# A change to a kernel

A Trainium2 kernel in Tile. Each change is traced through the code before it is run; then its result is given, and at the end why.

## The inputs

From the reference program:

~~~python
D_MODEL = 1024
BATCH = 1
SEQ = 256
DEPTH = 2
D_FF = 2816
RET_HEADS = 4
RET_QK_DIM = 128
RET_V_DIM = 128
RET_CHUNK = 128
MLA_HEADS = 8
MLA_NOPE = 64
MLA_ROPE = 32
MLA_V = 64
Q_LORA = 256
KV_LORA = 128
Q_BLOCK = 128
ROPE_THETA = 10000.0
EPS = 1e-6
RET_Q_W = RET_HEADS * RET_QK_DIM
RET_V_W = RET_HEADS * RET_V_DIM
IN_SPLITS = [RET_Q_W, RET_Q_W, RET_V_W, RET_V_W, Q_LORA, KV_LORA, MLA_ROPE]
IN_WIDTH = sum(IN_SPLITS)
IN_OFFSETS = list(np.cumsum(IN_SPLITS)[:-1])
MIX_WIDTH = RET_HEADS * RET_V_DIM + MLA_HEADS * MLA_V
kernel_name = "hybrid_retention_mla_macaron"
_drawn_inputs = setup_inputs
def setup_inputs(seed: int = 0) -> dict:
    key = jax.random.key(seed)
    ks = iter(jax.random.split(key, 32))
    L, D, F = DEPTH, D_MODEL, D_FF
    def w(shape, fan_in):
        return jax.random.normal(next(ks), shape, jnp.float32) * (fan_in ** -0.5)
    def gain(shape):
        return 1.0 + 0.02 * jax.random.normal(next(ks), shape, jnp.float32)
    x = jax.random.normal(next(ks), (BATCH, SEQ, D), jnp.float32)
    positions = jnp.broadcast_to(jnp.arange(SEQ, dtype=jnp.int32)[None], (BATCH, SEQ))
    return {
        "x": x,
        "positions": positions,
        "ffn1_norm": gain((L, D)),
        "ffn1_w_gate": w((L, D, F), D),
        "ffn1_w_up": w((L, D, F), D),
        "ffn1_w_down": w((L, F, D), F),
        "mix_norm": gain((L, D)),
        "w_in": w((L, D, IN_WIDTH), D),
        "ret_head_norm": gain((L, RET_HEADS, RET_V_DIM)),
        "q_lat_norm": gain((L, Q_LORA)),
        "w_uq": w((L, Q_LORA, MLA_HEADS * (MLA_NOPE + MLA_ROPE)), Q_LORA),
        "kv_lat_norm": gain((L, KV_LORA)),
        "w_ukv": w((L, KV_LORA, MLA_HEADS * (MLA_NOPE + MLA_V)), KV_LORA),
        "qn_nope": gain((L, MLA_NOPE)),
        "qn_rope": gain((L, MLA_ROPE)),
        "kn_nope": gain((L, MLA_NOPE)),
        "kn_rope": gain((L, MLA_ROPE)),
        "w_o": w((L, MIX_WIDTH, D), MIX_WIDTH),
        "ffn2_norm": gain((L, D)),
        "ffn2_w_gate": w((L, D, F), D),
        "ffn2_w_up": w((L, D, F), D),
        "ffn2_w_down": w((L, F, D), F),
    }
def setup_inputs(seed=0):
    import zlib
    import numpy as np
    out = dict(_drawn_inputs(seed))
    spreads = {}
    factors = {'ffn1_norm': 3.624,
     'ret_head_norm': 5.019,
     'q_lat_norm': 8.0,
     'kv_lat_norm': 8.0,
     'qn_nope': 8.0,
     'qn_rope': 8.0,
     'kn_nope': 8.0,
     'kn_rope': 8.0,
     'ffn2_norm': 5.107}
    for name, (base, spread) in spreads.items():
        noise = np.random.default_rng([zlib.crc32(name.encode()), seed]).standard_normal(out[name].shape)
        drawn = base * np.exp(spread * noise) if base else spread * noise
        out[name] = __import__('jax').numpy.asarray(drawn.astype(out[name].dtype))
    for name, factor in factors.items():
        out[name] = (out[name] * factor).astype(out[name].dtype)
    return out
~~~

## The kernel

This version passes the check below.

~~~python
import math
from contextlib import ExitStack
import numpy as np
import concourse.bacc as _bacc
import concourse.bass as bass
import concourse.tile as tile
from concourse import mybir
from concourse._compat import with_exitstack
from concourse.bass_utils import run_bass_kernel_spmd
from concourse.masks import make_identity
F32 = mybir.dt.float32
F32R = mybir.dt.float32r
I32 = mybir.dt.int32
AF = mybir.ActivationFunctionType
ALU = mybir.AluOpType
AX = mybir.AxisListType
P = 128
L = 2
D = 1024
KD = 8
S = 256
NT = 2
F = 2816
NF = 22
RH = 4
MH = 8
NOPE = 64
ROPE = 32
QK = NOPE + ROPE
EPS = 1e-6
SCALE = float(np.float32(QK) ** np.float32(-0.5))
NIF = 80
UW = 1024
RQ_SPLIT = [(0, 1, 2, 3), (4,), (5, 6, 7)]
RG_SPLIT = [(0, 1, 2, 3, 4), (5, 6, 7)]
C_MASK = 0
C_DEC = C_MASK + 384
C_INV = C_DEC + RH * 384
C_N3 = C_INV + NIF
C_N24 = C_N3 + 6
CW = C_N24 + 24
G_F1, G_MIX, G_F2, G_QL, G_KL, G_RH, G_QN, G_KN = 0, 8, 16, 24, 26, 27, 31, 32
GC = 33
GR = GC + 2 * ROPE
FFN_WIDTHS = [UW] * (2 * NF + NF)
WIDTHS = (FFN_WIDTHS + [2 * 416] * 4 + [UW] * 4 + [768] * 2 + [UW] + [UW] * 12 + [UW] * 8 + FFN_WIDTHS) * L
W_LAYER = sum(WIDTHS) // L
DN_ORDER = ([(d, k) for d in range(2) for k in range(NF - 2)] + [(d, k) for d in range(2) for k in (NF - 2, NF - 1)]
            + [(d, k) for d in range(2, KD) for k in range(NF)])
WO_ORDER = [(0, 0), (1, 0), (2, 0), (0, 1), (1, 1), (2, 1), (3, 0), (3, 1)]
def _short(v, bits):
    m, e = math.frexp(v)
    return math.ldexp(round(math.ldexp(m, bits)), e - bits)
@with_exitstack
def body(ctx: ExitStack, tc, xT_d, pos_d, cst_d, gn_d, w_d, out_d):
    nc = tc.nc
    const = ctx.enter_context(tc.tile_pool(name="const", bufs=1))
    wp = ctx.enter_context(tc.tile_pool(name="wp", bufs=3))
    xp = ctx.enter_context(tc.tile_pool(name="xp", bufs=1))
    hp = ctx.enter_context(tc.tile_pool(name="hp", bufs=1))
    tp = ctx.enter_context(tc.tile_pool(name="tp", bufs=2))
    ap = ctx.enter_context(tc.tile_pool(name="ap", bufs=1))
    sp = ctx.enter_context(tc.tile_pool(name="sp", bufs=2))
    mm2 = ctx.enter_context(tc.tile_pool(name="mm2", bufs=2, space=bass.MemoryType.PSUM))
    aux = ctx.enter_context(tc.tile_pool(name="aux", bufs=2, space=bass.MemoryType.PSUM))
    def ps2(name):
        return mm2.tile([P, 2, 512], F32, tag="mm2", name=name)
    def psS(name):
        return aux.tile([P, 512], F32, tag="sS", name=name)
    def ps1(name):
        return aux.tile([P, 512], F32, tag="aux", name=name)
    mm = nc.tensor.matmul
    tt = nc.vector.tensor_tensor
    stt = nc.vector.scalar_tensor_tensor
    ts = nc.vector.tensor_scalar
    act = nc.scalar.activation
    def split(h, lo, x, gain=None):
        if gain is None:
            act(out=h, in_=x, func=AF.Copy)
            tt(out=lo, in0=x, in1=h.bitcast(F32), op=ALU.subtract)
        else:
            act(out=h, in_=x, func=AF.Copy, scale=gain)
            stt(out=lo, in0=x, scalar=gain, in1=h.bitcast(F32), op0=ALU.mult, op1=ALU.subtract)
    units = []
    emitted = []
    off = [0]
    def add_unit(ncols, pieces=1, gains=None):
        units.append((off[0], ncols, pieces, gains))
        off[0] += ncols
        return len(units) - 1
    def emit_unit():
        o, n, pieces, gains = units[len(emitted)]
        i = len(emitted)
        assert n == WIDTHS[i]
        src = w_d[o * P:(o + n) * P].rearrange("(p c) -> p c", p=P)
        raw = wp.tile([P, UW], F32, tag="raw", name=f"raw{i}", bufs=4)
        hi = wp.tile([P, UW], F32R, tag="whi", name=f"whi{i}", bufs=7)
        lo = wp.tile([P, UW], F32R, tag="wlo", name=f"wlo{i}", bufs=7)
        step = n // pieces
        dstep = step if i < 4 else n
        for c in range(0, n, dstep):
            nc.sync.dma_start(out=raw[:, c:c + dstep], in_=src[:, c:c + dstep])
            if i == 0 and c == 0:
                nc.sync.dma_start(out=gn, in_=gn_d)
            if i < 2:
                xs = slice(UW * i + c, UW * i + c + dstep)
                nc.sync.dma_start(out=xt[:, xs], in_=xT_d[:, xs])
        segs = gains or [(c, step, None) for c in range(0, n, step)]
        for c, w, g in segs:
            split(hi[:, c:c + w], lo[:, c:c + w], raw[:, c:c + w], g)
        emitted.append((hi, lo))
    def get(i, ahead=2):
        while len(emitted) <= min(i + ahead, len(units) - 1):
            emit_unit()
        return emitted[i]
    xt = xp.tile([P, KD * S], F32, tag="x", name="x")
    x = [xt[:, d * S:(d + 1) * S] for d in range(KD)]
    gn = const.tile([P, L, GR], F32, name="gn")
    cst = const.tile([P, CW], F32, name="cst")
    posi = const.tile([P, NT], I32, name="posi")
    ident = const.tile([P, P], F32, name="ident")
    ones = const.tile([P, P], F32, name="ones")
    mhalf = const.tile([P, 8], F32, name="mhalf")
    plan = []
    for l in range(L):
        e = {}
        def ffn_units(first):
            gu = [add_unit(UW, 2 if first and f < 4 else 1) for f in range(2 * NF)]
            dn = [add_unit(UW) for _ in range(22)]
            return gu, dn
        e["f1"] = ffn_units(l == 0)
        e["ckq"] = [add_unit(2 * 416) for _ in range(4)]
        e["rq"] = [add_unit(UW) for _ in range(4)]
        gcol = lambda c: gn[:, l, c:c + 1]
        e["uq"] = [add_unit(768, 1, [(0, 768, gcol(G_QL + j))]) for j in range(2)]
        e["ukv"] = add_unit(1024, 1, [(0, 1024, gcol(G_KL))])
        for r in ("rg", "rk", "rv"):
            e[r] = [add_unit(UW) for _ in range(4)]
        hg = [(256 * j, 256, gcol(G_RH + j)) for j in range(RH)]
        e["wo"] = [add_unit(UW, 1, hg if half else None) for _, half in WO_ORDER]
        e["f2"] = ffn_units(False)
        plan.append(e)
    class Norm:
        pass
    def prep(d, st, gcol):
        xhl = hp.tile([P, 2, S], F32R, tag=f"xhl{d}", name=f"xhl{d}")
        split(xhl[:, 0], xhl[:, 1], x[d], gcol)
        st.xhl.append(xhl)
    def prep_sq(d, st, pool=False):
        sq = tp.tile([P, S], F32, tag="sq", name="sq", bufs=3)
        if pool:
            nc.gpsimd.tensor_tensor(out=sq, in0=x[d], in1=x[d], op=ALU.mult)
        else:
            act(out=sq, in_=x[d], func=AF.Square)
        if d == 0:
            st.acc = sq
        else:
            acc = tp.tile([P, S], F32, tag="acc", name="acc")
            (nc.gpsimd.tensor_tensor if pool else tt)(out=acc, in0=st.acc, in1=sq, op=ALU.add)
            st.acc = acc
    def new_norm():
        st = Norm()
        st.xhl = []
        return st
    def rsqrt(dst, src, k):
        if k <= 8:
            nc.gpsimd.tensor_tensor(out=dst, in0=src, in1=mhalf[:, :k], op=ALU.pow)
            return
        ts(out=dst.bitcast(I32), in0=src.bitcast(I32), scalar1=-0.5, scalar2=float(0x5F3759DF), op0=ALU.mult, op1=ALU.add)
        a = sp.tile([P, 48], F32, tag="nwa", name="nwa", bufs=1)[:, :k]
        b = sp.tile([P, 48], F32, tag="nwb", name="nwb", bufs=1)[:, :k]
        for _ in range(3):
            tt(out=a, in0=dst, in1=dst, op=ALU.mult)
            stt(out=b, in0=a, scalar=-0.5, in1=src, op0=ALU.mult, op1=ALU.mult)
            last = stt(out=dst, in0=b, scalar=1.5, in1=dst, op0=ALU.add, op1=ALU.mult)
        return last
    def rstd_of(st):
        ps = ps1("ss")
        for t in range(NT):
            tok = slice(t * P, (t + 1) * P)
            mm(out=ps[:, t:t + 1], lhsT=st.acc[:, tok], rhs=ones[:, 0:1], start=True, stop=True)
        ms = sp.tile([P, NT], F32, tag="ms", name="ms")
        ts(out=ms, in0=ps[:, :NT], scalar1=1.0 / D, scalar2=EPS, op0=ALU.mult, op1=ALU.add)
        st.ms = ms
    def rstd_rows(st):
        st.rstd = sp.tile([P, NT], F32, tag="rstd", name="rstd")
        rsqrt(st.rstd, st.ms, NT)
        st.dg = sp.tile([P, NT, P], F32, tag="dg", name="dg", bufs=1)
        for t in range(NT):
            ts(out=st.dg[:, t], in0=ident, scalar1=st.rstd[:, t:t + 1], scalar2=None, op0=ALU.mult)
    def rstd_bc(st):
        pb = ps1("rb")
        mm(out=pb[:, :S], lhsT=ones, rhs=st.dg.rearrange("p t c -> p (t c)"), start=True, stop=True)
        st.rbc = sp.tile([P, S], F32, tag="rbc", name="rbc", bufs=1)
        act(out=st.rbc, in_=pb[:, :S], func=AF.Copy)
    def block(ps, hi, lo, xhl, k, last):
        if k == 0:
            mm(out=ps, lhsT=hi, rhs=xhl.rearrange("p a s -> p (a s)"), start=True, stop=False)
            mm(out=ps[:, :S], lhsT=lo, rhs=xhl[:, 0], start=False, stop=False)
        else:
            mm(out=ps[:, :S], lhsT=lo, rhs=xhl[:, 0], start=False, stop=False)
            return mm(out=ps, lhsT=hi, rhs=xhl.rearrange("p a s -> p (a s)"), start=False, stop=last)
    def residual(d, ps, alpha):
        x1 = tp.tile([P, S], F32, tag="x1", name="x1")
        if alpha == 1.0:
            tt(out=x1, in0=ps[:, :S], in1=x[d], op=ALU.add)
            tt(out=x[d], in0=ps[:, S:], in1=x1, op=ALU.add)
        else:
            stt(out=x1, in0=ps[:, :S], scalar=alpha, in1=x[d], op0=ALU.mult, op1=ALU.add)
            stt(out=x[d], in0=ps[:, S:], scalar=alpha, in1=x1, op0=ALU.mult, op1=ALU.add)
    def ffn(st, gu, dn, nxt, gnext, first=False):
        h = []
        pgu = {}
        def gu_mm(f, ks=range(KD)):
            if f not in pgu:
                pgu[f] = ps2(f"gu{f}")
            ps = pgu[f]
            for k in ks:
                hi, lo = get(gu[2 * f + k // 4])
                for j in range(2):
                    c = slice((k % 4 * 2 + j) * P, (k % 4 * 2 + j + 1) * P)
                    m = block(ps[:, j], hi[:, c], lo[:, c], st.xhl[k], k, k == KD - 1)
            return m
        held = {}
        def gu_sum(f):
            ps = pgu.pop(f)
            a = tp.tile([P, 2, S], F32, tag="ga", name="ga")
            act(out=a, in_=ps[:, :, :S], func=AF.Copy)
            t = tp.tile([P, 2, S], F32, tag="gt", name="gt")
            tt(out=t, in0=ps[:, :, S:], in1=a, op=ALU.add)
            held[f] = t
        def gu_evict(f):
            if f not in held:
                gu_sum(f)
            t = held.pop(f)
            tt(out=t, in0=t, in1=st.rbc.unsqueeze(1).broadcast_to([P, 2, S]), op=ALU.mult)
            s = tp.tile([P, S], F32, tag="gs", name="gs")
            act(out=s, in_=t[:, 0], func=AF.Silu)
            hf = tp.tile([P, S], F32, tag="gh", name="gh")
            tt(out=hf, in0=s, in1=t[:, 1], op=ALU.mult)
            if f % 2 == 0:
                h.append(hp.tile([P, 2, 2, S], F32R, tag=f"h{f // 2}", name=f"h{f}"))
            hh = h[f // 2]
            split(hh[:, f % 2, 0], hh[:, f % 2, 1], hf)
        gu_mm(0)
        if first:
            m = gu_mm(1, range(6))
            with tc.issue_after(m.ins):
                rstd_of(st)
            rstd_rows(st)
            gu_mm(1, range(6, KD))
            gu_sum(0)
            m = gu_mm(2, range(3))
            with tc.issue_after(m.ins):
                rstd_bc(st)
            gu_evict(0)
            gu_evict(1)
            gu_mm(2, range(3, KD))
            gu_evict(2)
        else:
            rstd_of(st)
            rstd_rows(st)
            gu_mm(1, range(2))
            rstd_bc(st)
            gu_evict(0)
            gu_mm(1, range(2, KD))
            gu_evict(1)
        for f in range(3 if first else 2, NF):
            gu_mm(f)
            gu_evict(f)
        pss = {}
        for b, (d, k) in enumerate(DN_ORDER):
            if k == 0:
                pss[d] = (psS if d % 2 else ps1)(f"dn{d}")
            hi, lo = get(dn[b // 8])
            c = slice((b % 8) * P, (b % 8 + 1) * P)
            hk = h[k // 2][:, k % 2]
            if nxt is None and d == KD - 1:
                o = pss[d][:, :S]
                mm(out=o, lhsT=hi[:, c], rhs=hk[:, 0], start=(k == 0), stop=False)
                mm(out=o, lhsT=lo[:, c], rhs=hk[:, 0], start=False, stop=False)
                mm(out=o, lhsT=hi[:, c], rhs=hk[:, 1], start=False, stop=(k == NF - 1))
                if k == NF - 1:
                    stt(out=x[d], in0=o, scalar=0.5, in1=x[d], op0=ALU.mult, op1=ALU.add)
                    nc.sync.dma_start(out=out_d[d], in_=x[d])
                continue
            block(pss[d], hi[:, c], lo[:, c], hk, k, k == NF - 1)
            if k < NF - 1:
                continue
            residual(d, pss[d], 0.5)
            if nxt is not None:
                prep(d, nxt, gnext(d))
                prep_sq(d, nxt)
            else:
                nc.sync.dma_start(out=out_d[d], in_=x[d])
    def rope_tables():
        pf = const.tile([P, NT], F32, name="pf")
        nc.vector.tensor_copy(out=pf, in_=posi)
        two_pi = 2.0 * math.pi
        T1 = two_pi * 128.0
        a1 = _short(T1, 12)
        a2 = round((T1 - a1) * 2.0 ** 14) / 2.0 ** 14
        a3 = T1 - a1 - a2
        b1 = _short(two_pi, 12)
        b2 = two_pi - b1
        magic = 1.5 * 2.0 ** 23
        lim = 3.1415925
        cs = const.tile([P, 2, NT, NIF], F32, name="cs")
        ang = ap.tile([P, NT, NIF], F32, tag="rt0", name="ang")
        k1 = ap.tile([P, NT, NIF], F32, tag="rt1", name="k1")
        k2 = ap.tile([P, NT, NIF], F32, tag="rt2", name="k2")
        rr = ap.tile([P, 2, NT, NIF], F32, tag="rt3", name="rr")
        for t in range(NT):
            ts(out=ang[:, t], in0=cst[:, C_INV:C_INV + NIF], scalar1=pf[:, t:t + 1], scalar2=None, op0=ALU.mult)
        def rnd(k, src, period):
            ts(out=k, in0=src, scalar1=1.0 / period, scalar2=magic, op0=ALU.mult, op1=ALU.add)
            ts(out=k, in0=k, scalar1=magic, scalar2=None, op0=ALU.subtract)
        def sub(dst, k, c, src):
            stt(out=dst, in0=k, scalar=-c, in1=src, op0=ALU.mult, op1=ALU.add)
        rnd(k1, ang, T1)
        sub(ang, k1, a1, ang)
        sub(ang, k1, a2, ang)
        sub(k2, k1, a3, ang)
        rnd(k2, k2, two_pi)
        sub(ang, k2, b1, ang)
        sub(ang, k2, b2, ang)
        r = rr[:, 1]
        sub(r, k1, a3, ang)
        for edge, op, way in ((math.pi, ALU.is_gt, 1.0), (-math.pi, ALU.is_lt, -1.0)):
            ts(out=k1, in0=r, scalar1=edge, scalar2=None, op0=op)
            sub(r, k1, way * b1, r)
            sub(r, k1, way * b2, r)
        ts(out=r, in0=r, scalar1=lim, scalar2=-lim, op0=ALU.min, op1=ALU.max)
        stt(out=rr[:, 0], in0=r, scalar=-1.0, in1=r, op0=ALU.mult, op1=ALU.max)
        ts(out=rr[:, 0], in0=rr[:, 0], scalar1=-1.0, scalar2=math.pi / 2, op0=ALU.mult, op1=ALU.add)
        act(out=cs, in_=rr, func=AF.Sin)
        return cs
    def mix(l, st, e, cs, nxt, gnext):
        gcol = lambda c: gn[:, l, c:c + 1]
        def proj(us, width, ps, ks=range(KD), ahead=5):
            for k in ks:
                hi, lo = get(us[k // 2], ahead)
                c = slice((k % 2) * width, (k % 2 + 1) * width)
                for t in range(NT):
                    tok = slice(t * P, (t + 1) * P)
                    xh, xl = st.xhl[k][:, 0, tok], st.xhl[k][:, 1, tok]
                    o = ps[:, t, :width]
                    mm(out=o, lhsT=xh, rhs=hi[:, c], start=(k == 0), stop=False)
                    mm(out=o, lhsT=xh, rhs=lo[:, c], start=False, stop=False)
                    mm(out=o, lhsT=xl, rhs=hi[:, c], start=False, stop=(k == KD - 1))
            return ps
        pc = proj(e["ckq"], 416, ps2("ckq"))
        rstd_of(st)
        sv = sp.tile([P, 4, NT], F32, tag="sv", name="sv")
        ss = sp.tile([P, 3, NT], F32, tag="ss3", name="ss3")
        segs = ((0, 256), (256, 384), (384, 416))
        for t in range(NT):
            junk = tp.tile([P, 2 * S], F32, tag="ga", name="junk")
            for j, (a, b) in enumerate(segs):
                act(out=junk[:, a:b], in_=pc[:, t, a:b], func=AF.Square, accum_out=ss[:, j, t:t + 1])
        ts(out=sv[:, 0], in0=st.ms, scalar1=EPS, scalar2=None, op0=ALU.mult)
        tt(out=ss, in0=ss, in1=cst[:, C_N3:C_N3 + 6].rearrange("p (j t) -> p j t", t=NT), op=ALU.mult)
        tt(out=sv[:, 1:], in0=ss, in1=sv[:, 0:1].broadcast_to([P, 3, NT]), op=ALU.add)
        nc.vector.tensor_copy(out=sv[:, 0], in_=st.ms)
        rs = sp.tile([P, 4, NT], F32, tag="rs", name="rs")
        rsqrt(rs.rearrange("p j t -> p (j t)"), sv.rearrange("p j t -> p (j t)"), 8)
        rstd = rs[:, 0]
        ct = ap.tile([P, 3, NT, 64], F32, tag="ct", name="ct", bufs=1)
        for t in range(NT):
            r = rstd[:, t:t + 1]
            ts(out=ct[:, 0, t], in0=cs[:, 0, t, :64], scalar1=r, scalar2=None, op0=ALU.mult)
            ts(out=ct[:, 1, t], in0=cs[:, 1, t, :64], scalar1=r, scalar2=-1.0, op0=ALU.mult, op1=ALU.mult)
            ts(out=ct[:, 2, t], in0=cs[:, 1, t, :64], scalar1=r, scalar2=None, op0=ALU.mult)
        mq = ap.tile([P, NT, 4, 16], F32, tag="mq", name="mq", bufs=1)
        mk = ap.tile([P, NT, 4, 16], F32, tag="mk", name="mk", bufs=1)
        for m, go in ((mq, GC), (mk, GC + ROPE)):
            g1 = gn[:, l, go:go + 16].unsqueeze(1).broadcast_to([P, NT, 16])
            g2 = gn[:, l, go + 16:go + 32].unsqueeze(1).broadcast_to([P, NT, 16])
            cm, sm = cs[:, 0, :, 64:], cs[:, 1, :, 64:]
            gp = nc.gpsimd.tensor_tensor
            gp(out=m[:, :, 0], in0=cm, in1=g1, op=ALU.mult)
            gp(out=m[:, :, 1], in0=cm, in1=g2, op=ALU.mult)
            gp(out=m[:, :, 2], in0=sm, in1=g2, op=ALU.mult)
            gp(out=m[:, :, 3], in0=sm, in1=g1, op=ALU.mult)
        gqk = sp.tile([P, 1], F32, tag="gqk", name="gqk")
        nc.gpsimd.tensor_tensor(out=gqk, in0=gcol(G_QN), in1=gcol(G_KN), op=ALU.mult)
        def rot(dst, src, cosb, sinb, tmp, heads, n):
            sh = [P, heads, n]
            tt(out=tmp[:, :, 0], in0=src[:, :, 1], in1=sinb[0].broadcast_to(sh), op=ALU.mult)
            tt(out=tmp[:, :, 1], in0=src[:, :, 0], in1=sinb[1].broadcast_to(sh), op=ALU.mult)
            tt(out=dst[:, :, 0], in0=src[:, :, 0], in1=cosb[0].broadcast_to(sh), op=ALU.mult)
            tt(out=dst[:, :, 1], in0=src[:, :, 1], in1=cosb[1].broadcast_to(sh), op=ALU.mult)
            tt(out=dst[:, :, 0], in0=dst[:, :, 0], in1=tmp[:, :, 0], op=ALU.subtract)
            tt(out=dst[:, :, 1], in0=dst[:, :, 1], in1=tmp[:, :, 1], op=ALU.add)
        prq = ps2("rq")
        chl = []
        krt = []
        cns = []
        for t in range(NT):
            cn = tp.tile([P, 2 * S], F32, tag="gt", name="cn")
            for j, (a, b) in enumerate(segs):
                act(out=cn[:, a:b], in_=pc[:, t, a:b], func=AF.Copy, scale=rs[:, 1 + j, t:t + 1])
            cns.append(cn)
        for t in range(NT):
            proj(e["rq"], 512, prq, RQ_SPLIT[t], 3)
            cn = cns[t]
            pt = ps1("ctr")
            for j in range(3):
                nc.tensor.transpose(out=pt[:, j * P:(j + 1) * P], in_=cn[:, j * P:(j + 1) * P], identity=ident)
            ch = ap.tile([P, 2, 3, P], F32R, tag=f"chl{t}", name=f"chl{t}")
            split(ch[:, 0].rearrange("p j s -> p (j s)"), ch[:, 1].rearrange("p j s -> p (j s)"), pt[:, :384])
            chl.append(ch)
            kr = ap.tile([P, 1, 2, 16], F32, tag=f"kr{t}", name=f"kr{t}")
            kx = ap.tile([P, 1, 2, 16], F32, tag="kx", name="kx", bufs=2)
            m = mk[:, t]
            rot(kr, cn[:, 384:416].rearrange("p (o a b) -> p o a b", o=1, a=2),
                (m[:, 0:1], m[:, 1:2]), (m[:, 2:3], m[:, 3:4]), kx, 1, 16)
            krt.append(kr)
        def evict(ps, dst):
            for t in range(NT):
                act(out=dst[:, t], in_=ps[:, t], func=AF.Copy)
        def ret_rope(raw, tag, name):
            hv = raw.rearrange("p t (h a b) -> p t h a b", h=RH, a=2)
            x2 = hp.tile([P, NT, RH, 2, 64], F32, tag="h1", name="rx")
            for j in range(2):
                tt(out=x2[:, :, :, j], in0=hv[:, :, :, 1 - j],
                   in1=ct[:, 1 + j].unsqueeze(2).broadcast_to([P, NT, RH, 64]), op=ALU.mult)
            hf = raw.rearrange("p t (g b) -> p t g b", b=64)
            tt(out=hf, in0=hf, in1=ct[:, 0].unsqueeze(2).broadcast_to([P, NT, 2 * RH, 64]), op=ALU.mult)
            rf = raw.rearrange("p t c -> p (t c)")
            tt(out=rf, in0=rf, in1=x2.rearrange("p t h a b -> p (t h a b)"), op=ALU.add)
            out = hp.tile([P, RH, S], F32, tag=tag, name=name)
            for t in range(NT):
                pt = ps1("rtr")
                for h in range(RH):
                    nc.tensor.transpose(out=pt[:, h * P:(h + 1) * P], in_=raw[:, t, h * P:(h + 1) * P], identity=ident)
                act(out=out[:, :, t * P:(t + 1) * P], in_=pt.rearrange("p (h s) -> p h s", h=RH), func=AF.Copy)
            return out
        rqr = hp.tile([P, NT, 512], F32, tag="h8", name="rqr")
        proj(e["rq"], 512, prq, RQ_SPLIT[2], 3)
        evict(prq, rqr)
        qT = [hp.tile([P, 4, S], F32, tag=f"h{2 + i}", name=f"qT{i}") for i in range(2)]
        kT = [hp.tile([P, 4, S], F32, tag=f"h{4 + i}", name=f"kT{i}") for i in range(2)]
        vvt = hp.tile([P, NT, 512], F32, tag="h9", name="vv")
        vv = [vvt[:, t] for t in range(NT)]
        red = nc.vector.tensor_reduce
        qfs, kfs = [], []
        for t in range(NT):
            ch = chl[t]
            pq = ps2(f"q{t}")
            for half in range(2):
                o = pq[:, half, :384]
                for j in range(2):
                    hi, lo = get(e["uq"][j], 4)
                    c = slice(half * 384, half * 384 + 384)
                    mm(out=o, lhsT=ch[:, 0, j], rhs=hi[:, c], start=(j == 0), stop=False)
                    mm(out=o, lhsT=ch[:, 0, j], rhs=lo[:, c], start=False, stop=False)
                    mm(out=o, lhsT=ch[:, 1, j], rhs=hi[:, c], start=False, stop=(j == 1))
            hi, lo = get(e["ukv"], 4)
            pk = [ps1(f"k{t}"), ps1(f"v{t}")]
            for half in range(2):
                c = slice(half * 512, half * 512 + 512)
                mm(out=pk[half], lhsT=ch[:, 0, 2], rhs=hi[:, c], start=True, stop=False)
                mm(out=pk[half], lhsT=ch[:, 0, 2], rhs=lo[:, c], start=False, stop=False)
                mm(out=pk[half], lhsT=ch[:, 1, 2], rhs=hi[:, c], start=False, stop=True)
            qf = (hp if t else ap).tile([P, MH, QK], F32, tag="h7" if t else "qf", name="qf")
            act(out=qf.rearrange("p (a h) c -> p a (h c)", a=2), in_=pq[:, :, :384], func=AF.Copy)
            kf = (hp if t else ap).tile([P, MH, QK], F32, tag="h10" if t else "kf", name="kf")
            nc.vector.tensor_copy(out=kf[:, :, :NOPE], in_=pk[0].rearrange("p (h c) -> p h c", h=MH))
            act(out=vv[t], in_=pk[1], func=AF.Copy)
            act(out=kf[:, :, NOPE:], in_=krt[t].rearrange("p o a b -> p o (a b)").broadcast_to([P, MH, ROPE]), func=AF.Copy)
            qfs.append(qf)
            kfs.append(kf)
        prg = ps2("rg")
        get(e["rg"][3], 0)
        s24 = sp.tile([P, NT, 24], F32, tag="s24", name="s24")
        for t in range(NT):
            qf, kf = qfs[t], kfs[t]
            sqq = hp.tile([P, MH, QK], F32, tag="h1" if t else "h6", name="sqq")
            act(out=sqq, in_=qf, func=AF.Square)
            sqk = tp.tile([P, MH, NOPE], F32, tag="ga", name="sqk")
            act(out=sqk, in_=kf[:, :, :NOPE], func=AF.Square)
            red(out=s24[:, t, 0:8], in_=sqq[:, :, :NOPE], axis=AX.X, op=ALU.add)
            red(out=s24[:, t, 8:16], in_=sqq[:, :, NOPE:], axis=AX.X, op=ALU.add)
            red(out=s24[:, t, 16:24], in_=sqk, axis=AX.X, op=ALU.add)
        tt(out=s24, in0=s24, in1=cst[:, C_N24:C_N24 + 24].unsqueeze(1).broadcast_to([P, NT, 24]), op=ALU.mult)
        ts(out=s24, in0=s24, scalar1=EPS, scalar2=None, op0=ALU.add)
        r48 = sp.tile([P, NT, 24], F32, tag="r24", name="r24")
        newton = rsqrt(r48.rearrange("p t c -> p (t c)"), s24.rearrange("p t c -> p (t c)"), 48)
        for t in range(NT):
            qf, kf, r24 = qfs[t], kfs[t], r48[:, t]
            rb = lambda a, m: r24[:, a:a + MH].unsqueeze(2).broadcast_to([P, MH, m])
            tt(out=qf[:, :, :NOPE], in0=qf[:, :, :NOPE], in1=rb(0, NOPE), op=ALU.mult)
            qr = ap.tile([P, MH, 2, 16], F32, tag="qr", name="qr", bufs=1)
            tt(out=qr.rearrange("p h a b -> p h (a b)"), in0=qf[:, :, NOPE:], in1=rb(8, ROPE), op=ALU.mult)
            tt(out=kf[:, :, :NOPE], in0=kf[:, :, :NOPE], in1=rb(16, NOPE), op=ALU.mult)
            qx = ap.tile([P, MH, 2, 16], F32, tag="qx", name="qx", bufs=1)
            m = mq[:, t]
            rot(qf[:, :, NOPE:].rearrange("p h (a b) -> p h a b", a=2), qr,
                (m[:, 0:1], m[:, 1:2]), (m[:, 2:3], m[:, 3:4]), qx, MH, 16)
            proj(e["rg"], 512, prg, RG_SPLIT[t], 3 - RG_SPLIT[t][-1] // 2)
            for q4 in range(2):
                for src, dst, g in ((qf, qT, gqk[:QK]), (kf, kT, None)):
                    pt = ps1("qtr")
                    for h in range(4):
                        nc.tensor.transpose(out=pt[:QK, h * P:(h + 1) * P], in_=src[:, 4 * q4 + h], identity=ident)
                    o = dst[q4][:QK, :, t * P:(t + 1) * P]
                    i = pt[:QK].rearrange("p (h s) -> p h s", h=4)
                    if g is None:
                        act(out=o, in_=i, func=AF.Copy)
                    else:
                        act(out=o, in_=i, func=AF.Copy, scale=g)
        sg = [tp.tile([P, 512], F32, tag="gt", name="sg") for _ in range(NT)]
        for t in range(NT):
            act(out=sg[t], in_=prg[:, t], func=AF.Silu, scale=rstd[:, t:t + 1])
        with tc.issue_after(newton.ins):
            get(e["rk"][0], 2)
            rqT = ret_rope(rqr, "h0", "rqT")
        yhl = [None] * KD
        def head(h, po):
            ps = psS(f"s{h}")
            q, k = qT[h // 4][:QK, h % 4], kT[h // 4][:QK, h % 4]
            mm(out=ps[:, :P], lhsT=q[:, :P], rhs=k[:, :P], start=True, stop=True)
            mm(out=ps[:, P:384], lhsT=q[:, P:], rhs=k, start=True, stop=True)
            sm = ap.tile([P, 384], F32, tag="sm", name="sm", bufs=3)
            mx = sp.tile([P, 2], F32, tag="mx", name="mx", bufs=4)
            sums = sp.tile([P, 2], F32, tag="sums", name="sums", bufs=4)
            for t, (a, b) in enumerate(((0, P), (P, 384))):
                nc.vector.tensor_tensor_reduce(
                    out=sm[:, a:b], in0=ps[:, a:b], in1=cst[:, C_MASK + a:C_MASK + b], scale=-SCALE, scalar=3.0e38,
                    op0=ALU.add, op1=ALU.min, accum_out=mx[:, t:t + 1])
                act(out=sm[:, a:b], in_=sm[:, a:b], func=AF.Exp, bias=mx[:, t:t + 1],
                    scale=-1.0, accum_out=sums[:, t:t + 1])
            rc = sp.tile([P, 2], F32, tag="rc", name="rc", bufs=4)
            nc.vector.reciprocal(out=rc, in_=sums)
            for t, (a, b) in enumerate(((0, P), (P, 384))):
                act(out=sm[:, a:b], in_=sm[:, a:b], func=AF.Copy, scale=rc[:, t:t + 1])
            pp = ps1(f"pT{h}")
            for b in range(3):
                nc.tensor.transpose(out=pp[:, b * P:(b + 1) * P], in_=sm[:, b * P:(b + 1) * P], identity=ident)
            pT = ap.tile([P, 384], F32, tag="pT", name="pT", bufs=2)
            act(out=pT, in_=pp[:, :384], func=AF.Copy)
            r = slice(64 * (h % 2), 64 * (h % 2) + 64)
            c = slice(64 * h, 64 * h + 64)
            mm(out=po[r, :P], lhsT=vv[0][:, c], rhs=pT[:, :P], start=True, stop=True)
            mm(out=po[r, P:S], lhsT=vv[0][:, c], rhs=pT[:, P:S], start=True, stop=False)
            mm(out=po[r, P:S], lhsT=vv[1][:, c], rhs=pT[:, S:384], start=False, stop=True)
        rkr = hp.tile([P, NT, 512], F32, tag="h8", name="rkr")
        prk = ps2("rk")
        for h in range(MH):
            if h % 4 == 0:
                ym = hp.tile([P, 2, 2, S], F32R, tag=f"h{6 + h // 4}", name=f"ym{h // 4}")
            if h % 2 == 0:
                po = ps1(f"o{h // 2}")
            head(h, po)
            if h % 2 == 1:
                j = h % 4 // 2
                split(ym[:, j, 0], ym[:, j, 1], po[:, :S])
                yhl[RH + h // 2] = ym[:, j]
            if h < 4:
                proj(e["rk"], 512, prk, (2 * h, 2 * h + 1))
            if h == 3:
                evict(prk, rkr)
                prv = ps2("rv")
            if h == 4:
                rkT = ret_rope(rkr, "h1", "rkT")
                sd = []
                for r in range(RH):
                    ps = ps1(f"rs{r}")
                    mm(out=ps[:, :S], lhsT=rkT[:, r, :P], rhs=rqT[:, r], start=True, stop=True)
                    mm(out=ps[:, S:384], lhsT=rkT[:, r, P:], rhs=rqT[:, r, P:], start=True, stop=True)
                    sr = ap.tile([P, 384], F32, tag=f"sd{r}", name=f"sd{r}")
                    tt(out=sr, in0=ps[:, :384], in1=cst[:, C_DEC + 384 * r:C_DEC + 384 * (r + 1)], op=ALU.mult)
                    sd.append(sr)
            if h >= 4:
                proj(e["rv"], 512, prv, (2 * h - 8, 2 * h - 7))
        rv = hp.tile([P, NT, 512], F32, tag="h10", name="rv")
        for t in range(NT):
            ts(out=rv[:, t], in0=prv[:, t], scalar1=rstd[:, t:t + 1], scalar2=None, op0=ALU.mult)
        pss = {}
        def wo_unit(u):
            pr, half = WO_ORDER[u]
            if half == 0:
                if pr < 2:
                    pp = ps2(f"wo{pr}")
                    pss[pr] = [pp[:, 0], pp[:, 1]]
                else:
                    pss[pr] = [(psS if pr == 2 else ps1)(f"wo{pr}{i}") for i in range(2)]
            hi, lo = get(e["wo"][u])
            for ki in range(4):
                for i in range(2):
                    c = slice((2 * ki + i) * P, (2 * ki + i + 1) * P)
                    k = ki if half else 4 + ki
                    block(pss[pr][i], hi[:, c], lo[:, c], yhl[k], 4 * half + ki, half == 1 and ki == 3)
            if half:
                for i in range(2):
                    d = 2 * pr + i
                    residual(d, pss[pr][i], 1.0)
                    prep(d, nxt, gnext(d))
                    prep_sq(d, nxt)
        yr = [hp.tile([P, 2, 2, S], F32R, tag=f"h{i}", name=f"yr{i}") for i in range(2)]
        yn = hp.tile([P, NT, RH, P], F32, tag="h8", name="yn")
        pys = []
        for t in range(NT):
            py = ps1(f"ry{t}")
            for h in range(RH):
                c = slice(h * P, (h + 1) * P)
                if t == 0:
                    mm(out=py[:, c], lhsT=sd[h][:, :P], rhs=rv[:, 0, c], start=True, stop=True)
                else:
                    mm(out=py[:, c], lhsT=sd[h][:, P:S], rhs=rv[:, 0, c], start=True, stop=False)
                    mm(out=py[:, c], lhsT=sd[h][:, S:], rhs=rv[:, 1, c], start=False, stop=True)
            pys.append(py)
        for t in range(NT):
            py = pys[t]
            sq = tp.tile([P, RH, P], F32, tag="ga", name="ysq")
            act(out=sq.rearrange("p h e -> p (h e)"), in_=py, func=AF.Square)
            ss = sp.tile([P, RH], F32, tag="yss", name="yss")
            red(out=ss, in_=sq, axis=AX.X, op=ALU.add)
            ts(out=ss, in0=ss, scalar1=1.0 / P, scalar2=EPS, op0=ALU.mult, op1=ALU.add)
            ry = sp.tile([P, RH], F32, tag="yr", name="yr")
            rsqrt(ry, ss, RH)
            tt(out=yn[:, t].rearrange("p h e -> p (h e)"), in0=py, in1=sg[t], op=ALU.mult)
            tt(out=yn[:, t], in0=yn[:, t], in1=ry.unsqueeze(2).broadcast_to([P, RH, P]), op=ALU.mult)
        for u in range(2):
            wo_unit(u)
        for t in range(NT):
            pt = ps1("ytr")
            for h in range(RH):
                nc.tensor.transpose(out=pt[:, h * P:(h + 1) * P], in_=yn[:, t, h], identity=ident)
            tok = slice(t * P, (t + 1) * P)
            for i in range(2):
                split(yr[i][:, :, 0, tok], yr[i][:, :, 1, tok],
                      pt[:, i * S:(i + 1) * S].rearrange("p (h s) -> p h s", h=2))
        for h in range(RH):
            yhl[h] = yr[h // 2][:, h % 2]
        for u in range(2, 8):
            wo_unit(u)
    st = new_norm()
    nc.vector.memset(ones, 1.0)
    nc.gpsimd.memset(mhalf, -0.5)
    warm = const.tile([P, 1], F32, name="warm")
    act(out=warm, in_=ones[:, 0:1], func=AF.Silu)
    pw = ps1("warm")
    for _ in range(10):
        mm(out=pw[:, :P], lhsT=ones, rhs=ones, start=True, stop=True)
    get(0, 1)
    for d in range(KD):
        prep(d, st, gn[:, 0, G_F1 + d:G_F1 + d + 1])
    get(3, 0)
    for d in range(KD):
        prep_sq(d, st, True)
    make_identity(nc, ident)
    cs = None
    for l in range(L):
        e = plan[l]
        col = lambda base, ll=l: (lambda d: gn[:, ll, base + d:base + d + 1])
        n1 = new_norm()
        ffn(st, *e["f1"], n1, col(G_MIX), l == 0)
        if l == 0:
            nc.sync.dma_start(out=cst, in_=cst_d)
            nc.sync.dma_start(out=posi, in_=pos_d)
            cs = rope_tables()
        n2 = new_norm()
        mix(l, n1, e, cs, n2, col(G_F2))
        if l + 1 < L:
            st = new_norm()
            ffn(n2, *e["f2"], st, col(G_F1, l + 1))
        else:
            ffn(n2, *e["f2"], None, None)
def _consts():
    c = np.zeros((P, CW), np.float32)
    tri = np.where(np.arange(P)[:, None] >= np.arange(P)[None, :], 0.0, -1e30).astype(np.float32)
    c[:, C_MASK:C_MASK + P] = tri
    c[:, C_MASK + 2 * P:C_MASK + 3 * P] = tri
    lg = np.log(1.0 - 2.0 ** (-5.0 - np.arange(RH, dtype=np.float64)))
    m = np.arange(P)[:, None]
    cc = np.arange(S)[None, :]
    rel = cc - m
    for h in range(RH):
        dec = np.where(rel >= 0, np.exp(np.maximum(rel, 0) * lg[h]), 0.0) * P ** -0.5
        c[:, C_DEC + 384 * h:C_DEC + 384 * h + S] = dec
        c[:, C_DEC + 384 * h + S:C_DEC + 384 * (h + 1)] = dec[:, :P]
    o = C_INV
    for dim in (P, ROPE):
        e = np.arange(0, dim, 2, dtype=np.float32) / np.float32(dim)
        inv = np.float32(1.0) / (10000.0 ** e.astype(np.float64)).astype(np.float32)
        c[:, o:o + dim // 2] = inv
        o += dim // 2
    c[:, C_N3:C_N3 + 6] = np.repeat(np.array([1 / 256, 1 / 128, 1 / 32], np.float32), NT)
    c[:, C_N24:C_N24 + 24] = np.repeat(np.array([1 / 64, 1 / 32, 1 / 64], np.float32), 8)
    return c
def _pack_w(l, a):
    out = np.empty((P, W_LAYER), np.float32)
    o = 0
    def put(blk):
        nonlocal o
        n = blk.size // P
        out[:, o:o + n] = blk.reshape(P, n)
        o += n
    def ffn(p):
        g = a[p + "_w_gate"][l].reshape(KD, P, NF, P)
        u = a[p + "_w_up"][l].reshape(KD, P, NF, P)
        gu = np.stack([g, u], axis=3)
        put(gu.transpose(1, 2, 0, 3, 4))
        wd = a[p + "_w_down"][l].reshape(NF, P, KD, P)
        put(np.stack([wd[k, :, d] for d, k in DN_ORDER], axis=1))
    ffn("ffn1")
    w = a["w_in"][l].reshape(KD, P, -1)
    put(w[:, :, 2048:].transpose(1, 0, 2))
    put(w[:, :, :512].transpose(1, 0, 2))
    put(a["w_uq"][l].reshape(2, P, 768).transpose(1, 0, 2))
    kv = a["w_ukv"][l].reshape(P, MH, 2, 64)
    put(kv.transpose(0, 2, 1, 3))
    for j in (3, 1, 2):
        put(w[:, :, 512 * j:512 * (j + 1)].transpose(1, 0, 2))
    wo = a["w_o"][l].reshape(2, 4, P, 4, 2, P)
    for pr, half in WO_ORDER:
        put(wo[1 - half, :, :, pr].transpose(1, 0, 2, 3))
    ffn("ffn2")
    assert o == W_LAYER
    return out
def _pack_g(a):
    g = np.ones((P, L, GR), np.float32)
    for l in range(L):
        for name, c, k in (("ffn1_norm", G_F1, 8), ("mix_norm", G_MIX, 8), ("ffn2_norm", G_F2, 8),
                           ("q_lat_norm", G_QL, 2), ("kv_lat_norm", G_KL, 1), ("ret_head_norm", G_RH, 4)):
            g[:, l, c:c + k] = a[name][l].reshape(k, P).T
        g[:NOPE, l, G_QN] = a["qn_nope"][l]
        g[:NOPE, l, G_KN] = a["kn_nope"][l]
        g[:, l, GC:GC + ROPE] = a["qn_rope"][l][None]
        g[:, l, GC + ROPE:] = a["kn_rope"][l][None]
    return g
def kernel(**inputs):
    a = {k: np.asarray(v) for k, v in inputs.items()}
    xT = np.ascontiguousarray(a["x"].reshape(S, KD, P).transpose(2, 1, 0).reshape(P, KD * S))
    pos = np.ascontiguousarray(a["positions"].reshape(NT, P).T)
    cols = np.concatenate([_pack_w(l, a) for l in range(L)], axis=1)
    ends = np.cumsum(WIDTHS)
    w = np.concatenate([cols[:, e - n:e].ravel() for e, n in zip(ends, WIDTHS)])
    arrays = {"xT": xT, "pos": pos, "cst": _consts(), "gains": _pack_g(a), "w": w}
    nc = _bacc.Bacc("TRN2", target_bir_lowering=False, num_devices=1)
    aps = [nc.dram_tensor(k, v.shape, mybir.dt.from_np(v.dtype), kind="ExternalInput").ap()
           for k, v in arrays.items()]
    out = nc.dram_tensor("out_0_dram", (KD, P, S), F32, kind="ExternalOutput").ap()
    with tile.TileContext(nc) as tc:
        body(tc, *aps, out)
    nc.compile()
    r = run_bass_kernel_spmd(nc, [arrays], core_ids=[0])
    o = r.results[0]["out_0_dram"].reshape(D, S).T
    return np.ascontiguousarray(o).reshape(1, S, D)
~~~

## The check

Each version is built for the chip and then run in the instruction-level simulator with its race detector on. The run must end, and the outputs must be finite and agree with the reference within bounds. A version can fail by a data race, a semaphore race, a deadlock, NaN or inf, wrong values, a read of memory that it has not written, or a refusal by the build. The simulator fills memory that was never written with NaN and refuses most reads of bytes that still belong to an earlier tile. Tile gives a tile its slot at its first write; tiles of one tag take their slots in the order in which the code first writes them, while other ready work may be reordered; a deadlock over slots is found when the kernel is built. The race detector takes semaphore waits and drains, with what follows from them, as order. Queue order serves between TensorE's matmuls and transposes, except in the row-tile case below; on another engine it does not order a compute instruction's write after an earlier compute instruction's read, whatever the distance. It also counts as data races, when nothing orders them, two engines on one PSUM bank and 32-partition quadrant, reads included; two matmuls from different row tiles of one tiling mode into one bank and quadrant; and two Pool instructions in which different Q7 cores both read or both write the same 16 partitions, the cores being counted from each operand's start partition. A wait on an engine's compute instruction covers its earlier compute instructions. Most reads of SBUF or PSUM bytes last written under another tensor's name are refused, padding included.

## Change 1, to the kernel above

~~~diff
--- before.py
+++ after.py
@@ -200,6 +200,25 @@
         else:
             mm(out=ps[:, :S], lhsT=lo, rhs=xhl[:, 0], start=False, stop=False)
             return mm(out=ps, lhsT=hi, rhs=xhl.rearrange("p a s -> p (a s)"), start=False, stop=last)
+    turn = [0]
+    def block_run(blocks):
+        new = [key for key, *_, first, last in blocks if first]
+        def his():
+            for key, ps, hi, lo, xhl, first, last in blocks:
+                mm(out=ps, lhsT=hi, rhs=xhl.rearrange("p a s -> p (a s)"), start=first, stop=last)
+        def los(which):
+            for key, ps, hi, lo, xhl, first, last in blocks:
+                if which(key in new):
+                    mm(out=ps[:, :S], lhsT=lo, rhs=xhl[:, 0], start=False, stop=False)
+        lo_before = turn[0] == 1 or any(last for *_, last in blocks)
+        if lo_before:
+            los(lambda first: not first)
+            his()
+            los(lambda first: first)
+        else:
+            his()
+            los(lambda first: True)
+        turn[0] = 0 if lo_before else 1
     def residual(d, ps, alpha):
         x1 = tp.tile([P, S], F32, tag="x1", name="x1")
         if alpha == 1.0:
@@ -215,12 +234,22 @@
             if f not in pgu:
                 pgu[f] = ps2(f"gu{f}")
             ps = pgu[f]
-            for k in ks:
-                hi, lo = get(gu[2 * f + k // 4])
-                for j in range(2):
-                    c = slice((k % 4 * 2 + j) * P, (k % 4 * 2 + j + 1) * P)
-                    m = block(ps[:, j], hi[:, c], lo[:, c], st.xhl[k], k, k == KD - 1)
-            return m
+            if first and f < 3:
+                for k in ks:
+                    hi, lo = get(gu[2 * f + k // 4])
+                    for j in range(2):
+                        c = slice((k % 4 * 2 + j) * P, (k % 4 * 2 + j + 1) * P)
+                        m = block(ps[:, j], hi[:, c], lo[:, c], st.xhl[k], k, k == KD - 1)
+                return m
+            for u in range(2):
+                sel = [k for k in ks if k // 4 == u]
+                if not sel:
+                    continue
+                hi, lo = get(gu[2 * f + u])
+                turn[0] = u
+                block_run([(j, ps[:, j], hi[:, (k % 4 * 2 + j) * P:(k % 4 * 2 + j + 1) * P],
+                            lo[:, (k % 4 * 2 + j) * P:(k % 4 * 2 + j + 1) * P], st.xhl[k], k == 0, k == KD - 1)
+                           for k in sel for j in range(2)])
         held = {}
         def gu_sum(f):
             ps = pgu.pop(f)
@@ -269,6 +298,20 @@
             gu_mm(f)
             gu_evict(f)
         pss = {}
+        turn[0] = 0
+        group = []
+        def flush(ds):
+            if group:
+                block_run(list(group))
+                group.clear()
+            for d in ds:
+                residual(d, pss[d], 0.5)
+                if nxt is not None:
+                    prep(d, nxt, gnext(d))
+                    prep_sq(d, nxt)
+                else:
+                    nc.sync.dma_start(out=out_d[d], in_=x[d])
+        done = []
         for b, (d, k) in enumerate(DN_ORDER):
             if k == 0:
                 pss[d] = (psS if d % 2 else ps1)(f"dn{d}")
@@ -276,6 +319,9 @@
             c = slice((b % 8) * P, (b % 8 + 1) * P)
             hk = h[k // 2][:, k % 2]
             if nxt is None and d == KD - 1:
+                if group:
+                    flush(done)
+                    done = []
                 o = pss[d][:, :S]
                 mm(out=o, lhsT=hi[:, c], rhs=hk[:, 0], start=(k == 0), stop=False)
                 mm(out=o, lhsT=lo[:, c], rhs=hk[:, 0], start=False, stop=False)
@@ -284,15 +330,12 @@
                     stt(out=x[d], in0=o, scalar=0.5, in1=x[d], op0=ALU.mult, op1=ALU.add)
                     nc.sync.dma_start(out=out_d[d], in_=x[d])
                 continue
-            block(pss[d], hi[:, c], lo[:, c], hk, k, k == NF - 1)
-            if k < NF - 1:
-                continue
-            residual(d, pss[d], 0.5)
-            if nxt is not None:
-                prep(d, nxt, gnext(d))
-                prep_sq(d, nxt)
-            else:
-                nc.sync.dma_start(out=out_d[d], in_=x[d])
+            group.append((d, pss[d], hi[:, c], lo[:, c], hk, k == 0, k == NF - 1))
+            if k == NF - 1:
+                done.append(d)
+            if b % 8 == 7 or b == len(DN_ORDER) - 1:
+                flush(done)
+                done = []
     def rope_tables():
         pf = const.tile([P, NT], F32, name="pf")
         nc.vector.tensor_copy(out=pf, in_=posi)
@@ -587,11 +630,11 @@
                 else:
                     pss[pr] = [(psS if pr == 2 else ps1)(f"wo{pr}{i}") for i in range(2)]
             hi, lo = get(e["wo"][u])
-            for ki in range(4):
-                for i in range(2):
-                    c = slice((2 * ki + i) * P, (2 * ki + i + 1) * P)
-                    k = ki if half else 4 + ki
-                    block(pss[pr][i], hi[:, c], lo[:, c], yhl[k], 4 * half + ki, half == 1 and ki == 3)
+            if u == 0:
+                turn[0] = 0
+            block_run([(i, pss[pr][i], hi[:, (2 * ki + i) * P:(2 * ki + i + 1) * P],
+                        lo[:, (2 * ki + i) * P:(2 * ki + i + 1) * P], yhl[ki if half else 4 + ki],
+                        half == 0 and ki == 0, half == 1 and ki == 3) for ki in range(4) for i in range(2)])
             if half:
                 for i in range(2):
                     d = 2 * pr + i
~~~

### Trace

1. The diff, hunk by hunk.
- Hunk 1 adds `turn = [0]` and `block_run(blocks)`. It issues `hi` matmuls (512 columns) and `lo` matmuls (columns 0..255) in separate sweeps.
- Hunk 2 changes `gu_mm`: the old path stays for `first and f < 3`, otherwise there is one run per weight unit into `mm2` tiles, keyed by `j`.
- Hunk 3 adds `group`, `flush`, `done` and a turn reset for the down projection (tags `aux` and `sS`).
- Hunk 4 flushes before the special d = 7 path when `nxt is None`.
- Hunk 5 appends blocks to `group`, flushing every 8 blocks.
- Hunk 6 turns `wo_unit` into one run per unit, keyed by `i`. No tile size, pool or tag changes.

2. Unpacking in `block_run`. Each tuple is `(key, ps, hi, lo, xhl, first, last)`. `for key, *_, first, last in blocks` takes items 0, 5 and 6, and `for *_, last` takes item 6. `new` lists every key whose start block is in the run. In `los`, the test is `which(key in new)`, so all blocks of a new key are classed together, later k included. `lambda first: not first` and `lambda first: first` partition the blocks, so each `lo` is issued exactly once on either branch.

3. Does a `lo` ever precede its own bank's start matmul? By the Trainium skill's PSUM page, a start matmul clears the written bits of the whole bank in the quadrants it writes, so an earlier `lo` would be lost. In the `lo_before` branch, only keys not in `new` go ahead of `his()`; new keys wait until after it. In the other branch all `lo`s follow. Within `his()`, blocks keep list order, so k = 0 with `start=True` is first for its key. It writes all 512 columns, so later `lo` matmuls on `ps[:, :S]` find set bits and add. The question closes provided that different keys are different banks and one key is one tile in a run.

4. Gate/up, normal f. Here `ps = ps2(...)` is `[P, 2, 512]` F32, so `ps[:, j]` is 2048 bytes, one bank per j. u = 0: `turn[0] = 0`, no last, `his` for k 0..3 with j 0 and 1, then 8 `lo`s. The starts are k = 0, j = 0 and k = 0, j = 1, in separate banks. u = 1: turn is 1, `new` is empty, so 8 `lo`s and then 8 `hi`s; the last two carry `stop=True` at k = 7. Columns `(k % 4 * 2 + j) * P` match the old `c`, with a maximum of 7*128..1024.

5. Gate/up, split calls. In a non-first ffn, `gu_mm(1, range(2))` gives sel [0, 1] in u = 0 and an empty sel in u = 1, skipped by `continue`. Then `range(2, KD)` gives sel [2, 3]: `turn[0] = 0`, `new` empty, `his` then `lo`s with no start. Then u = 1 gives [4..7] ending in stop. The tile is kept in `pgu[1]`; `gu_evict(0)` between them pops only f = 0. Correct sums result.

6. Does anyone use the value that `gu_mm` no longer returns? `m.ins` is used after `gu_mm(1, range(6))` and `gu_mm(2, range(3))`, both under `if first`. Both satisfy `first and f < 3`, so `return m` is reached. For f = 3 onward the value is ignored.

7. Down projection, early trips. `DN_ORDER` has 40 + 4 + 132 = 176 entries, 22 groups of 8.
- b 0..7: d0 k0..7, turn 0, `his` then `lo`s; turn becomes 1.
- b 8..15: d0 k8..15, `lo`s then `his`; turn 0.
- b 16..23: d0 k16..19 and d1 k0..3, `his` first. d1 starts before its `lo`s, and d0 is in another tile.
- b 40..47: d0 k20,21, d1 k20,21, d2 k0..3. `last` forces `lo_before`: four `lo`s for d0/d1, eight `hi`s, four `lo`s for d2. Nothing is added to d0 or d1 after their stops. `done` is [0, 1].

8. Middle and last groups. b 64..71 holds d2 k20,21 and d3 k0..5, handled the same way. b 104..111 is d4 k16..21 and d5 k0,1. b 168..175 is d7 k14..21, flushed by `b % 8 == 7`. No key is both first and last in a run, since 22 blocks exceed 8, so no trailing `lo` follows a stop.

9. Weight lifetime. A group could have mixed units if boundaries disagreed. `dn[b // 8]` changes exactly when `b % 8 == 0`, straight after a flush. `get` is called at the first block of each unit, before its matmuls as before, and emits up to i + 2. With `bufs=7` on `whi` and `wlo`, unit i + 2 reuses the slot of i - 5, whose readers are already issued. Raw has four slots and is consumed by its own splits.

10. Can the later residual make a slot cycle? dn2's first write now precedes `residual(0)`. `aux` has two slots: dn0 holds one; the other belonged to `rb`, already copied to `rbc`. dn4 (b 88) needs dn0's slot, released by the flush at b 47. For `sS`, dn3 joins dn1, and dn5 (b 110) needs dn1's slot, released at b 47. dn6 (b 132) follows dn2, released at b 71; dn7 (b 154) follows dn3, released at b 87. The slot waits all point to work earlier in PE order.

11. Bank sharing. While VectorE reads dn0 the PE may write dn3 or others, but each tile is a full 2 KiB bank. Each residual is issued after all matmuls of its own tile, and TensorE completes matmuls in order by the Trainium skill's TensorE page, so waiting on the latest write covers the earlier ones.

12. The final ffn, `nxt is None`. d7 starts at b = 154, and 154 % 8 = 2, so `group` holds b 152,153, which are d6 k20,21. The branch flushes these: `lo`s, `hi`s, residual of 6, output DMA. Then `done = []`. Later d7 trips see an empty group and `continue`; at k = 21 the old `stt` and DMA run. No d is missed or written twice. The 152/153 operands came from `dn[19]`, the same unit as b = 154.

13. Delayed `prep` and `prep_sq`: they still run in d order 0..7, so `st.xhl.append` keeps its indices and `acc` begins at `d == 0`. The previous `xhl{d}` readers, all gate/up matmuls, are issued earlier.

14. `wo_unit`. u0 (0,0): turn 0, `his` then `lo`s. u1 (1,0): turn 1, but both keys are new, so `his` then `lo`s; turn 0. u2 (2,0): `his` first. u3, u4, u5 contain last, so `lo`s then `his`. u6 (3,0): turn 0, `his` first. u7: `lo`s then `his`. Keys i = 0, 1 are `pp[:, 0]`, `pp[:, 1]` or two tiles, hence separate banks. `half == 0 and ki == 0` equals the old `4 * half + ki == 0`.

15. Are the `yhl` entries ready? Half 0 uses 4..7, set in the head loop. Half 1 begins at u3, after `yhl[h] = yr[...]`. Operand shapes `[P, 2, S]` and F32R on both sides are those of `block`.

16. Weighing. Every product is still added once, only the fp32 addition order differs, and no new memory or engine is touched. The riskiest access is a mixed run such as b 40..47, where d2's start must precede its `lo`s while d0's and d1's `lo`s come before their stop. `los(lambda first: not first)`, `his()`, `los(lambda first: first)` closes it. The forecast is that the version passes.

Verdict before the run: it passes the check (chance of passing: 95 in 100).

### Result

The version passed the check. It also gave the right result on a Trainium2 chip.

## Why change 1 passed

A near version read memory that it had not written, or went out of bounds:

~~~text
RuntimeError: Attempt to read data for psum tensor dn2_1566 (id: 28) accessed memory that's potentially conflicting with
  - rb_314 (line 71, id: 6)
~~~

From that version to this one:

~~~diff
--- before.py
+++ after.py
@@ -203,13 +203,12 @@
     turn = [0]
     def block_run(blocks):
-        m = None
+        new = [key for key, *_, first, last in blocks if first]
         def his():
-            for ps, hi, lo, xhl, first, last in blocks:
-                mm(out=ps, lhsT=hi, rhs=xhl.rearrange("p a s -> p (a s)"), start=first,
-                   stop=last and lo_before and not first)
+            for key, ps, hi, lo, xhl, first, last in blocks:
+                mm(out=ps, lhsT=hi, rhs=xhl.rearrange("p a s -> p (a s)"), start=first, stop=last)
         def los(which):
-            for ps, hi, lo, xhl, first, last in blocks:
-                if which(first):
-                    mm(out=ps[:, :S], lhsT=lo, rhs=xhl[:, 0], start=False, stop=last and not (lo_before and not first))
+            for key, ps, hi, lo, xhl, first, last in blocks:
+                if which(key in new):
+                    mm(out=ps[:, :S], lhsT=lo, rhs=xhl[:, 0], start=False, stop=False)
         lo_before = turn[0] == 1 or any(last for *_, last in blocks)
         if lo_before:
@@ -249,5 +248,5 @@
                 hi, lo = get(gu[2 * f + u])
                 turn[0] = u
-                block_run([(ps[:, j], hi[:, (k % 4 * 2 + j) * P:(k % 4 * 2 + j + 1) * P],
+                block_run([(j, ps[:, j], hi[:, (k % 4 * 2 + j) * P:(k % 4 * 2 + j + 1) * P],
                             lo[:, (k % 4 * 2 + j) * P:(k % 4 * 2 + j + 1) * P], st.xhl[k], k == 0, k == KD - 1)
                            for k in sel for j in range(2)])
@@ -332,5 +331,5 @@
                     nc.sync.dma_start(out=out_d[d], in_=x[d])
                 continue
-            group.append((pss[d], hi[:, c], lo[:, c], hk, k == 0, k == NF - 1))
+            group.append((d, pss[d], hi[:, c], lo[:, c], hk, k == 0, k == NF - 1))
             if k == NF - 1:
                 done.append(d)
@@ -634,5 +633,5 @@
             if u == 0:
                 turn[0] = 0
-            block_run([(pss[pr][i], hi[:, (2 * ki + i) * P:(2 * ki + i + 1) * P],
+            block_run([(i, pss[pr][i], hi[:, (2 * ki + i) * P:(2 * ki + i + 1) * P],
                         lo[:, (2 * ki + i) * P:(2 * ki + i + 1) * P], yhl[ki if half else 4 + ki],
                         half == 0 and ki == 0, half == 1 and ki == 3) for ki in range(4) for i in range(2)])
~~~

The easiest place to break is a mixed run such as b 40..47. It holds d0 k 20,21, d1 k 20,21 and d2 k 0..3. Since d0 and d1 carry `last`, `lo_before` is true. `new = [key for key, *_, first, last in blocks if first]` with `if which(key in new)` classes all four d2 blocks together, so their `lo` matmuls come after `his()`, whose k = 0 matmul has `start=True`. The d0 and d1 `lo`s stay ahead of their `stop`.

The near version tested `which(first)` per block. In that run d2 k 1..3 count as not first, so three `lo`s with `start=False` accumulate into dn2 before its start matmul. The `aux` tag has two slots, and the order `warm`, `ss`, `rb`, `dn0`, `dn2` puts dn2 in rb's slot. The message names exactly dn2 and rb.

Deciding rules: the message shows that accumulating onto bytes last written as another tile is refused. The PSUM skill page says that a matmul without a start adds where the bit is set, and that a later start clears the bank's bits and overwrites, losing the earlier sums. The near version's `wo_unit(1)` likely had the same order, as turn is 1 there; the run stopped earlier. The near version on a chip is not run.

The trace in hindsight. Steps 2 and 3 decided it, with step 7 working the exact run b 40..47 in which the near version failed. Recounted: 176 blocks, 22 groups, d2 from b 44, d4 from b 88, d7 from b 154, and wo turns 0, 1, 0 for u0 to u2 all agree with the code. Step 10 also placed dn2 in the slot that `rb` had held, as the message confirms. The pass settles the slot-cycle question of step 10 for the build, and the reordered fp32 sums of step 16 for the check; the right result on the chip is reported separately. No step rested on left-out lines.

To carry over. When matmuls of several accumulation groups are reordered into sweeps, check for each group that its `start=True` matmul is issued before every other one of that group, above all in runs that end one group and begin another.
